# A change to a kernel

A Trainium2 kernel in raw Bass. Each change is traced through the code before it is run; then its result is given, and at the end why.

## The inputs

From the reference program:

~~~python
D_MODEL = 1024
BATCH = 1
SEQ = 512
DEPTH = 2
GRID_W = 64
CTX_LEN = 256
N_EVEN = (DEPTH + 1) // 2
N_ODD = DEPTH // 2
HEAD_DIM = 64
ATTN_HEADS = (D_MODEL // 2) // HEAD_DIM
ATTN_KV_HEADS = ATTN_HEADS // 4
ATTN_GROUP = ATTN_HEADS // ATTN_KV_HEADS
WINDOW = 128
ATTN_BLOCK = 128
ROPE_BASE = 10000.0
HGRN_EXPAND = 128
HGRN_WIDTH = D_MODEL // 2
HGRN_HEADS = HGRN_WIDTH // HGRN_EXPAND
HGRN_DK = HGRN_EXPAND
HGRN_DV = HGRN_EXPAND
CHUNK = 64
RET_HEADS = 4
RET_DK = D_MODEL // RET_HEADS
RET_DV = 2 * RET_DK
RET_BASE = 10000.0
FFN_HIDDEN = -(-8 * D_MODEL // (3 * 256)) * 256
A_Q = ATTN_HEADS * HEAD_DIM
A_KV = ATTN_KV_HEADS * HEAD_DIM
EVEN_PARTS = (('a_q', A_Q), ('a_k', A_KV), ('a_v', A_KV), ('b_q', HGRN_WIDTH), ('b_ff', HGRN_WIDTH),
              ('b_fb', HGRN_WIDTH), ('b_i', HGRN_WIDTH), ('b_g', HGRN_WIDTH))
EVEN_IN = A_Q + 2 * A_KV + 5 * HGRN_WIDTH
EVEN_OUT = A_Q + HGRN_HEADS * HGRN_DV
ODD_OUT = RET_HEADS * RET_DV
EPS = 1e-6
DEPTH_2 = 1
def setup_inputs(seed=0):
    out = dict(first_inputs(seed))
    for name, value in second_inputs(seed + 1).items():
        if name != "x":
            out[name + "_2"] = value
    return out
def setup_inputs(seed=0):
    import zlib
    import numpy as np
    out = dict(_drawn_inputs(seed))
    spreads = {}
    factors = {'norm_g': 4.55,
     'attn_qk_norm_g': 8.0,
     'attn_sink': 8.0,
     'hgrn_out_norm_g': 8.0,
     'hgrn_lb': 8.0,
     'norm_w_2': 7.304,
     'ada_b_2': 8.0,
     'a_log_2': 2.966,
     'dn_norm_w_2': 8.0,
     'final_norm_w_2': 2.786}
    for name, (base, spread) in spreads.items():
        noise = np.random.default_rng([zlib.crc32(name.encode()), seed]).standard_normal(out[name].shape)
        drawn = base * np.exp(spread * noise) if base else spread * noise
        out[name] = jnp.asarray(drawn.astype(out[name].dtype))
    for name, factor in factors.items():
        out[name] = (out[name] * factor).astype(out[name].dtype)
    return out
~~~

## The kernel

This version passes the check below. Parts that the changes do not touch are left out, as marked.

~~~python
from contextlib import ExitStack
import numpy as np
import concourse.bass as bass
from concourse import mybir
F32 = mybir.dt.float32
F32R = mybir.dt.float32r
U32 = mybir.dt.uint32
ALU = mybir.AluOpType
ACT = mybir.ActivationFunctionType
AX_X = mybir.AxisListType.X
P = 128
D = 1024
DC = D // P
LAT, CTX = 512, 256
TOK = LAT + CTX
EPS = 1e-6
FFN = 2816
HALF = FFN // P // 2
# ... lines 19 to 68 left out
    first = np.where((k >= P) & (k <= q + P), 0.0, NEG)
# ... lines 70 to 74 left out
    pair = np.zeros((P, 2, P), f)
# ... lines 76 to 79 left out
SMALL = {}
# ... lines 81 to 87 stand in the diff
STREAM = [("aq", 2, 8, 256), ("akv", 1, 8, 256), ("bq", 2, 8, 256),
          ("bg", 2, 8, 256), ("bf", 4, 8, 256), ("bi", 2, 8, 256), ("eo", 4, 8, 256)]
# ... lines 90 to 98 left out
SHARED = {"ckv0": ("rqk", 4), "ckv1": ("rv", 0)}
# ... lines 100 to 104 left out
        self.begun = False
# ... lines 106 to 124 left out
        self.free = joined
# ... lines 126 to 132 stand in the diff
        first = pairs
# ... lines 134 to 141 left out
def program(nc, io):
    plan = []
    for name, n, kc, nt in STREAM:
        src, first = SHARED.get(name, (name, 0))
        plan += [(io["w_" + src], first + t, kc * nt) for t in range(n)]
    shapes = {name: (n, kc, nt) for name, n, kc, nt in STREAM}
    ring = Ring(plan)
    room = Map(-(-nc.sbuf_base // 32) * 32, nc.sbuf_top // 32 * 32)
# ... lines 150 to 159 stand in the diff
        def stage_block():
            return nc.Block(no_gpsimd_drain=True)
        small = sb(top, "small", [P, SMALLS])
        ident = sb(top, "ident", [P, P])
        ones = sb(top, "ones", [P, P])
        stage = sb(top, "stage", [P, 2, SLOT])
        x_lat = sb(top, "x_lat", [P, DC, LAT])
        mods = sb(top, "mods", [P, 2, 48, 2])
        ada = sb(top, "ada", [P, 24])
        scale_of = sb(top, "scale_of", [P, 2, 2, 2, DC])
        scale_2 = sb(top, "scale_2", [P, DC])
        def cols(name):
            a, b = SMALL[name]
            return small[:, a:b]
        eps_col = cols("eps")
        small_loaded, loaded = sem("vectors_loaded"), sem("inputs_loaded")
# ... lines 176 to 185 left out
        def issue_next(sp, upto_tile):
            while ring.issued < min(upto_tile, len(plan)):
                src, index, words = plan[ring.issued]
                issue(sp, ring.issued % 2, ring.issued, src, index, words)
                ring.issued += 1
# ... lines 191 to 210 left out
        def counted_from(sems, first):
            again = id(sems) in used_before
            used_before.add(id(sems))
            if again or first:
                with stage_block() as block:
                    @block.vector
                    def _(dve):
                        for k, s in sems.items():
                            if again:
                                dve.sem_clear(s)
                            if k in first:
# ... lines 222 to 228 stand in the diff
            units_of = units if callable(units) else lambda t: units
            U = len(units_of(0))
            c0 = ring.unit
            with ExitStack() as scope:
# ... lines 233 to 244 left out
                def results(j):
                    return [acc[:, (c0 + j * U + u) % 2] for u in range(U)]
                def counts(t):
                    return lambda u: t * U + (c0 + u + 1)
                with stage_block() as block:
                    @block.sync
# ... lines 251 to 257 stand in the diff
                            slot = landed(act, t, j)
                            if not isinstance(t, int) or t >= 2:
                                act.wait_ge(unit_done, (t - 1) * U + c0)
                            nc.scalar.copy(w_hi[:, slot, 0:size], stage[:, slot, 0:size]).then_inc(hi_ready, 1)
                        if not begun:
                            round_hi(0, 0)
                        if made:
                            made["act"](act)
                        def body(t, j, last):
                            if not last:
                                round_hi(t + 1, 1 - j)
                            elif ahead:
# ... lines 270 to 276 stand in the diff
                            pool.wait_ge(hi_ready, t + (ring.split + 1))
                            if not isinstance(t, int) or t >= 2:
                                wait(pool, unit_done, (t - 1) * U + c0)
                            slot = slot_of(j)
                            nc.gpsimd.tensor_tensor(w_lo[:, slot, 0:size], stage[:, slot, 0:size],
                                                    w_hi[:, slot, 0:size].bitcast(F32), ALU.subtract)\
                                .then_inc(lo_ready, 1)
# ... lines 284 to 290 stand in the diff
                    def _(pe):
                        if made and made["pe"]:
                            made["pe"](pe)
                        def body(t, j, last):
                            hi = w_hi[:, slot_of(j), 0:words].rearrange("p (k n) -> p k n", k=kc)
                            lo = w_lo[:, slot_of(j), 0:words].rearrange("p (k n) -> p k n", k=kc)
                            for u, unit in enumerate(units_of(t)):
# ... lines 298 to 302 left out
                                for part in ("hi", "lo"):
# ... lines 304 to 306 left out
                                    for k in range(kc):
                                        if made and made["ready"] and part == "hi" and u == 0 and isinstance(t, int) and t == 0:
                                            pe.wait_ge(made["ready"], made["first"] + k + 1)
                                        for xi, x in enumerate((x_hi, x_lo) if part == "hi" else (x_hi,)):
# ... lines 311 to 317 left out
                                            else:
                                                mm = nc.tensor.matmul(out[:, 0, 0:unit[3]], x[:, k, unit[1]],
# ... lines 320 to 332 stand in the diff
        def share_weight_buffers(scope):
# ... lines 334 to 336 left out
            ring.buffers = [sb(scope, f"shared{shared_scopes[0]}_w_{part}", [P, 2, SLOT], F32R) for part in ("hi", "lo")]
            scope.callback(drop)
        shared_scopes = [0]
        ALL = [(0, LAT), (LAT, CTX)]
        ONLY_LAT = [(0, LAT)]
        def feature_units(segs, nt=256):
# ... lines 343 to 349 stand in the diff
            S = norm_sem
            done = {k: norm_done.get(k, 0) for k in S}
            def source(scope):
                squares = sb(scope, f"norm{n}_squares", [P, 2, T])
                rstd = sb(scope, f"norm{n}_rstd", [P, T])
# ... lines 355 to 360 stand in the diff
                        for s, m, _, _ in groups:
# ... lines 362 to 368 left out
                    for c in range(DC):
                        act.wait_ge(S["scaled"], done["scaled"] + c + 1)
                        for s, m, _, b in groups:
                            last = nc.scalar.activation(hi[:, c, s:s + m], scaled[:, c % 2, s:s + m],
# ... lines 373 to 378 stand in the diff
                            mm = nc.tensor.matmul(total[:, b, 0:m], ones[:], squares[:, c % 2, s:s + m],
# ... lines 380 to 385 stand in the diff
                    def low(c):
                        dve.wait_ge(S["hi"], done["hi"] + c + 1)
                        for s, m, _, b in groups:
                            last = nc.vector.scalar_tensor_tensor(
                                lo[:, c, s:s + m], scaled[:, c % 2, s:s + m], b(c),
                                hi[:, c, s:s + m].bitcast(F32), ALU.add, ALU.subtract)
                        last.then_inc(S["lo"], 1)
# ... lines 393 to 398 stand in the diff
                                ALU.mult, ALU.mult)
# ... lines 400 to 405 stand in the diff
                         ("lo", DC)):
# ... lines 407 to 409 left out
        cut_sem = {"hi": sem("cut_hi"), "lo": sem("cut_lo")}
        cut_done = [0]
        def cut(src, hi, lo, chunks):
            base = cut_done[0]
            cut_done[0] += chunks
            def source(scope):
                def of_act(act):
                    with act.Fori(0, chunks) as c:
                        nc.scalar.copy(hi[:, bass.ds(c, 1), :], src[:, bass.ds(c, 1), :]).then_inc(cut_sem["hi"], 1)
                def of_dve(dve):
                    with dve.Fori(0, chunks) as c:
                        dve.wait_ge(cut_sem["hi"], c + (base + 1))
                        nc.vector.tensor_tensor(lo[:, bass.ds(c, 1), :], src[:, bass.ds(c, 1), :],
                                                hi[:, bass.ds(c, 1), :].bitcast(F32), ALU.subtract)\
                            .then_inc(cut_sem["lo"], 1)
                return dict(act=of_act, pe=None, dve=of_dve, ready=cut_sem["lo"], first=base)
# ... lines 426 to 432 stand in the diff
            for half in (0, 1):
                base = ffn_done[0]
                ffn_done[0] += HALF
                with ExitStack() as scope:
                    h_hi = sb(scope, f"ffn{layer}{half}_hi", [P, HALF, T], F32R)
                    h_lo = sb(scope, f"ffn{layer}{half}_lo", [P, HALF, T], F32R)
                    with ExitStack() as inner:
# ... lines 440 to 448 left out
                                .then_inc(ffn_sem["hi"], 1)
                        def evac_dve(dve, t, j, count, res):
                            dve.wait_ge(unit_done, count(1))
                            dve.wait_ge(unit_free, count(0))
                            wait(dve, ffn_sem["lo"], t + base)
                            for b, (s, m) in enumerate(segs):
                                last = nc.vector.tensor_tensor(hidden[:, s:s + m], res[1][:, b, 0:m],
                                                               gate[:, s:s + m], ALU.mult)
                            last.then_inc(unit_free, 1)
                            dve.wait_ge(ffn_sem["hi"], t + (base + 1))
                            nc.vector.tensor_tensor(h_lo[:, bass.ds(t, 1), :],
                                                    hidden[:].rearrange("p (o n) -> p o n", o=1),
# ... lines 461 to 468 stand in the diff
                for u in range(per_tile):
                    dve.wait_ge(unit_done, count(u))
                    for b, (s, m) in enumerate(segs):
# ... lines 472 to 474 left out
                        last = nc.vector.scalar_tensor_tensor(
# ... lines 476 to 481 left out
        with stage_block() as block:
            @block.sync
            def _(sp):
                sp.dma_start(small[:], io["small"]).then_inc(small_loaded, 16)
                sp.dma_start(ident[:], io["ident"]).then_inc(loaded, 16)
            @block.vector
            def _(dve):
                for s in (unit_done, unit_free):
                    dve.sem_inc(s, ring.unit)
                for s in ffn_sem.values():
# ... lines 492 to 623 stand in the diff
        def gates_of(layer, which, v):
            m = 24 * which + 16
            return mods[:, layer, m:m + 8, v]
        def copy_units(buf, first, per_tile=2, func=ACT.Identity):
            def evac(act, t, j, count, res):
                for u in range(per_tile):
# ... lines 630 to 635 left out
                            res[u][:, b:b + 1, 0:m], func)
# ... lines 637 to 650 stand in the diff
        attend_sem = {}
        for k in attend_jobs + ("queries", "reciprocal", "normed", "out", "out_read", "log", "lse"):
            attend_sem[k] = sem("attend_" + k)
# ... lines 654 to 808 left out
        mixed_0 = sb(mix, "mixed_0", [P, DC, TOK])
# ... lines 810 to 816 stand in the diff
        v_pad = sb(attn, "v_pad", [P, 8, P])
        pad_ready = sem("pads_zeroed")
# ... lines 819 to 829 stand in the diff
            nc.scalar.copy(qk[:, 4, LAT:TOK], res[0][:, 1, 0:CTX]).then_inc(unit_free, 1)
            for b in range(6):
                act.wait_ge(unit_done, count(1 + b))
# ... lines 833 to 930 left out
                def _(sp):
                    sp.wait_ge(window_ready, 16)
                @block.vector
                def _(dve):
                    nc.vector.memset(q_zero[:], 0.0).then_inc(zeroed, 1)
# ... lines 936 to 966 left out
        def head_norm(tag, heads, per, width, out, gain=None, gate=None, within=False, each=None):
            S = counted_from(head_norm_sem, {})
            segs = [(s, min(512, width - s)) for s in range(0, width, 512)]
            def source(scope):
# ... lines 971 to 1003 left out
                def of_dve(dve):
                    for h in range(heads):
# ... lines 1006 to 1018 left out
                        if gate is not None:
                            dve.wait_ge(S["scaled"], h + 1)
                            for j in range(per):
                                last = nc.vector.tensor_tensor(out(h, j), out(h, j), gate(h, j), ALU.mult)
# ... lines 1023 to 1031 left out
                    def _(act):
                        made["act"](act)
                    @block.tensor
                    def _(pe):
                        made["pe"](pe)
                    @block.vector
                    def _(dve):
                        made["dve"](dve)
        gla = ExitStack()
# ... lines 1041 to 1052 stand in the diff
            def evac(act, t, j, count, res):
# ... lines 1054 to 1092 left out
                def _(sp):
                    sp.dma_start(tri64[:], io["tri64"]).then_inc(gs["tables"], 16)
                    sp.dma_start(restart, io["restart"]).then_inc(gs["tables"], 16)
# ... lines 1096 to 1214 left out
                def _(pool):
                    for n in range(JOBS):
                        pool.wait_ge(gs["k"], n + 1)
                        pool.wait_ge(gs["exp"], n + 1)
                        for scaled in (k_end, k_ref):
                            nc.gpsimd.tensor_tensor(scaled[:, n % 2, :], scaled[:, n % 2, :], gate_of(n), ALU.mult)\
                                .then_inc(gs["k_scaled"], 1)
# ... lines 1222 to 1290 left out
        with ExitStack() as scope:
# ... lines 1292 to 1298 stand in the diff
        v_tok = sb(ret_keys, "ret_v", [P, TOK // P, 2048])
# ... lines 1300 to 1321 left out
                def _(sp):
                    sp.dma_start(rope[:], io["retrope"]).then_inc(rope_loaded, 16)
                    sp.wait_ge(rope_loaded, 16)
# ... lines 1325 to 1350 left out
                def _(sp):
                    for h in range(RET_H):
                        if h >= 2:
                            sp.wait_ge(rs["decayed"], (h - 1) * KB)
                        sp.dma_start(table[:, h % 2, :], io["decay"][h]).then_inc(rs[f"table_{h % 2}"], 16)
# ... lines 1356 to 1392 left out
                def _(act):
                    for h in range(RET_H):
                        act.wait_ge(rs["mixed"], (h + 1) * KB)
                        for e in range(4):
                            last = nc.scalar.copy(ret_out(h, e), p_mixed[:, e, :])
                        last.then_inc(rs["mixed_read"], 1)
# ... lines 1399 to 1402 left out
        def gate_linear(name, x_hi, x_lo, buf, func, other=None, ahead=False, source=None):
# ... lines 1404 to 1438 left out
        with ExitStack() as scope:
# ... lines 1440 to 1446 stand in the diff
        norm_f = norm_split(x_only, [(0, LAT, lambda c: scale_2[:, c:c + 1], lambda c: ada[:, c:c + 1])], t_hi, t_lo)
# ... lines 1448 to 1501 left out
                def _(sp):
                    sp.wait_ge(dc["tables"], 32)
# ... lines 1504 to 1519 left out
                    nc.vector.tensor_tensor(a_in[:], ba[:, :, DN_H:2 * DN_H], per_head(cols("dt_bias")), ALU.add)\
# ... lines 1521 to 1543 left out
        def two_of(name, shape, count=2):
# ... lines 1545 to 1565 left out
                def _(dve):
                    for s in d.values():
                        dve.sem_clear(s)
# ... lines 1569 to 1605 left out
                        nc.vector.tensor_copy(v_copy[a][:], head(a, 2)).then_inc(d["small"], 1)
# ... lines 1607 to 1618 left out
                        nc.vector.tensor_copy(last_col[a][:], spread[:, P - 1:LAT:P]).then_inc(d["small"], 1)
# ... lines 1620 to 1629 left out
                        nc.vector.tensor_tensor(bg_col[a][:], bg_col[a][:], b_col[a][:], ALU.mult).then_inc(d["small"], 1)
# ... lines 1631 to 1805 left out
            def _(sp):
                sp.dma_start(near[:], io["near"]).then_inc(dil_tables, 16)
                sp.dma_start(dil[:], io["dil"]).then_inc(dil_tables, 16)
                sp.wait_ge(dil_tables, 32)
            @block.vector
            def _(dve):
                nc.vector.memset(qk_t[:, :, 0:P], 0.0)
                nc.vector.memset(v_t[:, 0, :], 0.0)
                nc.vector.memset(q_zero_t[:], 0.0).then_inc(dil_zeroed, 1)
# ... lines 1815 to 1864 left out
                def _(sp):
                    sp.dma_start(pair_of[:], io["pair"]).then_inc(gw["pair"], 16)
# ... lines 1867 to 1881 left out
                def _(act):
                    act.wait_ge(gw["shifted"], 1)
                    nc.scalar.activation(logs[:], logs[:], ACT.Exp).then_inc(gw["exp"], 1)
# ... lines 1885 to 1899 left out
                    nc.vector.tensor_tensor(top_log[:], logs[:, 0, :], logs[:, 1, :], ALU.add).then_inc(gw["sum"], 1)
                    dve.wait_ge(gw["sum"], 1)
                    nc.vector.tensor_tensor(top_log[:], top_log[:], logs[:, 2, :], ALU.add).then_inc(gw["sum"], 1)
# ... lines 1903 to 1938 left out
                def _(sp):
                    for c in range(0, DC, 2):
                        if c < DC - 2:
                            sp.wait_ge(chunk_ready, c + 2)
                        else:
                            sp.wait_ge(head_norm_sem["scaled"], 1)
                        sp.dma_start(io["y"][:, c:c + 2, :], x_lat[:, c:c + 2, :]).then_inc(stored, 16)
                    sp.wait_ge(stored, 16 * DC // 2)
                @block.scalar
                def _(act):
                    made["act"](act)
                @block.tensor
                def _(pe):
                    made["pe"](pe)
                @block.vector
                def _(dve):
                    made["dve"](dve)
def layout(inp):
# ... lines 1957 to 1959 left out
    def col(a):
        return a.reshape(-1, P).T
    def rows(a):
        return np.broadcast_to(a.reshape(1, -1), (P, a.size))
    def tiles(w, nt=256):
        k, n = w.shape
        w = w.reshape(k // P, P, n // nt, nt).transpose(2, 1, 0, 3)
        return np.ascontiguousarray(w).reshape(n // nt, P, -1)
# ... lines 1968 to 1970 left out
    parts = dict(
        mod_b=col(f["mod_b"].reshape(-1)), ada_b=col(f["ada_b_2"][0]), norm_g=col(f["norm_g"].reshape(-1)),
        norm_w=col(f["norm_w_2"][0]), final_w=col(f["final_norm_w_2"]),
        qk_g=np.tile(f["attn_qk_norm_g"][0].T, (2, 1)), sink=rows(f["attn_sink"][0]),
# ... lines 1975 to 1984 stand in the diff
    out["w_bq"], out["w_bf"] = tiles(w[:, 768:1280]), tiles(w[:, 1280:2304])
# ... lines 1986 to 1989 left out
    for layer in (0, 1):
# ... lines 1991 to 1993 left out
        for half in (0, 1):
# ... lines 1995 to 2013 left out
    io = {k[3:]: nc.dram_tensor(k, a.shape, mybir.dt.from_np(a.dtype), kind="ExternalInput").ap()
          for k, a in arrays.items()}
# ... lines 2016 to 2019 left out
~~~

## The check

Each version is built for the chip and then run in the instruction-level simulator with its race detector on. The run must end, and the outputs must be finite and agree with the reference within bounds. A version can fail by a data race, a semaphore race, a deadlock, NaN or inf, wrong values, a read of memory that it has not written, or a refusal by the build. The simulator fills memory that was never written with NaN and refuses most reads of bytes that still belong to an earlier tile. The race detector takes semaphore waits and drains, with what follows from them, as order. Queue order serves between TensorE's matmuls and transposes, except in the row-tile case below; on another engine it does not order a compute instruction's write after an earlier compute instruction's read, whatever the distance. It also counts as data races, when nothing orders them, two engines on one PSUM bank and 32-partition quadrant, reads included; two matmuls from different row tiles of one tiling mode into one bank and quadrant; and two Pool instructions in which different Q7 cores both read or both write the same 16 partitions, the cores being counted from each operand's start partition. A wait on an engine's compute instruction covers its earlier compute instructions. Most reads of SBUF or PSUM bytes last written under another tensor's name are refused, padding included.

## Change 1, to the kernel above

~~~diff
--- before.py
+++ after.py
@@ -81,7 +81,7 @@
 _at = 0
 for _name, _width in (("mod_b", 96), ("ada_b", 24), ("norm_g", 32), ("norm_w", 8), ("final_w", 8),
                       ("qk_g", 2), ("sink", 8), ("lb", 8), ("hgrn_g", 1), ("conv", 96), ("a_log", 8),
-                      ("dt_bias", 8), ("dn_w", 1), ("cond", 16), ("cond_2", 8), ("eps", 1)):
+                      ("dt_bias", 8), ("dn_w", 1), ("eps", 1)):
     SMALL[_name] = (_at, _at + _width)
     _at += _width
 SMALLS = _at
@@ -126,7 +126,11 @@
 def wait(eng, sem, count):
     if not isinstance(count, int) or count > 0:
         eng.wait_ge(sem, count)
-def over_tiles(eng, n, body, peel=0):
+def over_tiles(eng, n, body, peel=0, unrolled=False):
+    if unrolled:
+        for t in range(n):
+            body(t, t % 2, t == n - 1)
+        return
     pairs = (n - 1) // 2
     first = min(peel, pairs)
     if pairs - first == 1:
@@ -150,10 +154,12 @@
     with ExitStack() as top:
         def sem(name):
             return top.enter_context(nc.semaphore(name))
+        places = {}
         def sb(scope, name, shape, dtype=F32):
             size = -(-int(np.prod(shape[1:])) * 4 // 32) * 32
             at = room.take(size)
             scope.callback(room.give, at, size)
+            places[name] = at
             return nc.alloc_sbuf_tensor_at(name, shape, dtype, offset=at)
         def psum(scope, name, shape):
             return scope.enter_context(nc.psum_tensor(name, shape, F32))
@@ -222,7 +228,7 @@
                                 dve.sem_inc(s, first[k])
             return sems
         def linear(name, x_hi, x_lo, units, evac_act=None, evac_dve=None, source=None, ahead=False,
-                   loads=()):
+                   loads=(), side=None):
             n, kc, nt = shapes[name]
             assert plan[ring.tile][0] is io["w_" + SHARED.get(name, (name, 0))[0]]
             words = kc * nt
@@ -251,7 +257,12 @@
                     def _(sp):
                         for dst, table, ready in loads:
                             sp.dma_start(dst, io[table]).then_inc(ready, 16)
-                        issue_stage(sp, n)
+                        if side is None:
+                            issue_stage(sp, n)
+                        else:
+                            for t in range(n):
+                                issue_next(sp, ring.tile + t + 3)
+                                side["sp"](sp, t)
                     @block.scalar
                     def _(act):
                         def round_hi(t, j, size=words):
@@ -270,7 +281,7 @@
                                 round_hi(n, n % 2, next_words)
                             if evac_act:
                                 evac_act(act, t, j, counts(t), results(j))
-                        over_tiles(act, n, body)
+                        over_tiles(act, n, body, unrolled=side is not None)
                     @block.gpsimd
                     def _(pool):
                         def take_lo(t, j, size=words):
@@ -284,7 +295,7 @@
                         def body(t, j, last):
                             if not (begun and isinstance(t, int) and t == 0):
                                 take_lo(t, j)
-                        over_tiles(pool, n, body, peel=1 if begun else 0)
+                        over_tiles(pool, n, body, peel=1 if begun else 0, unrolled=side is not None)
                         if ahead:
                             take_lo(n, n % 2, next_words)
                     @block.tensor
@@ -320,13 +331,18 @@
                                                                       w[:, k, unit[2]:unit[2] + unit[3]],
                                                                       start=begin, stop=end)
                                 mm.then_inc(unit_done, 1)
-                        over_tiles(pe, n, body, peel=1 if made else 0)
+                        over_tiles(pe, n, body, peel=1 if made else 0, unrolled=side is not None)
                     @block.vector
                     def _(dve):
                         if made:
                             made["dve"](dve)
-                        if evac_dve:
-                            over_tiles(dve, n, lambda t, j, last: evac_dve(dve, t, j, counts(t), results(j)))
+                        def body(t, j, last):
+                            if side is not None:
+                                side["dve"](dve, t)
+                            if evac_dve:
+                                evac_dve(dve, t, j, counts(t), results(j))
+                        if evac_dve or side is not None:
+                            over_tiles(dve, n, body, unrolled=side is not None)
             ring.tile += n
             ring.split += n
             ring.unit += n * U
@@ -343,7 +359,7 @@
             return [("F", c, segs) for c in range(0, nt, P)]
         norm_sem = {k: sem("norm_" + k) for k in ("squares", "summed", "root", "rstd", "scaled", "hi", "lo")}
         norms = [0]
-        def norm_split(x_of, groups, hi, lo):
+        def norm_split(x_of, groups, hi, lo, inputs=(), scales=None):
             n = norms[0]
             norms[0] += 1
             T = sum(g[1] for g in groups)
@@ -355,6 +371,8 @@
                 scaled = squares
                 total = psum(scope, f"norm{n}_total", [P, 2, 512])
                 def of_act(act):
+                    for landed_sem, count in inputs:
+                        act.wait_ge(landed_sem, count)
                     for c in range(DC):
                         if c >= 2:
                             act.wait_ge(S["summed"], done["summed"] + c - 1)
@@ -373,6 +391,8 @@
                                                         ACT.Identity, bias=b(c))
                         last.then_inc(S["hi"], 1)
                 def of_pe(pe):
+                    for landed_sem, count in inputs:
+                        pe.wait_ge(landed_sem, count)
                     for c in range(DC):
                         pe.wait_ge(S["squares"], done["squares"] + c + 1)
                         for b, (s, m, _, _) in enumerate(groups):
@@ -380,6 +400,11 @@
                                                   start=c == 0, stop=c == DC - 1)
                         mm.then_inc(S["summed"], 1)
                 def of_dve(dve):
+                    if scales is not None:
+                        for landed_sem, count in inputs:
+                            dve.wait_ge(landed_sem, count)
+                        scales(dve, 0)
+                        scales(dve, 1)
                     dve.wait_ge(S["root"], done["root"] + 1)
                     nc.vector.reciprocal(rstd[:], rstd[:]).then_inc(S["rstd"], 1)
                     dve.wait_ge(S["rstd"], done["rstd"] + 1)
@@ -393,6 +418,8 @@
                     for c in range(DC):
                         if c >= 2:
                             dve.wait_ge(S["lo"], done["lo"] + c - 1)
+                        if scales is not None:
+                            dve.wait_ge(first_scaled, c + 1)
                         for s, m, a, _ in groups:
                             last = nc.vector.scalar_tensor_tensor(
                                 scaled[:, c % 2, s:s + m], x_of(c, s, m), a(c), rstd[:, s:s + m],
@@ -400,6 +427,8 @@
                         last.then_inc(S["scaled"], 1)
                         if c >= 1:
                             low(c - 1)
+                        if scales is not None:
+                            scales(dve, c + 2)
                     low(DC - 1)
                 return dict(act=of_act, pe=of_pe, dve=of_dve, ready=S["lo"], first=done["lo"])
             for k, m in (("squares", DC), ("summed", DC), ("root", 1), ("rstd", 1), ("scaled", DC), ("hi", DC),
@@ -426,7 +455,7 @@
             return source
         ffn_sem = {k: sem("ffn_" + k) for k in ("hi", "lo")}
         ffn_done = [1]
-        def feed_forward(layer, x_hi, x_lo, segs, residual, source):
+        def feed_forward(layer, x_hi, x_lo, segs, residual, source, in_side=None, out_side=()):
             T = sum(m for _, m in segs)
             weights = ExitStack()
             share_weight_buffers(weights)
@@ -461,8 +490,11 @@
                                                     h_hi[:, bass.ds(t, 1), :].bitcast(F32), ALU.subtract)\
                                 .then_inc(ffn_sem["lo"], 1)
                         linear(f"f{layer}i{half}", x_hi, x_lo, feature_units(segs), evac_act, evac_dve,
-                               source if half == 0 else None, ahead=True)
-                    linear(f"f{layer}o{half}", h_hi, h_lo, [("F", 0, segs)], None, residual, ahead=half == 0)
+                               source if half == 0 else None, ahead=True, side=in_side(inner) if in_side and half == 0 else None)
+                    with ExitStack() as inner:
+                        side = out_side[half](inner) if out_side else None
+                        linear(f"f{layer}o{half}", h_hi, h_lo, [("F", 0, segs)], None, residual, ahead=half == 0,
+                               side=side)
             weights.close()
         def add_residual(segs, gates, per_tile):
             def evac(dve, t, j, count, res):
@@ -492,132 +524,110 @@
                     dve.sem_inc(s, ffn_done[0])
                 dve.sem_inc(rope_turned, 1)
                 dve.sem_inc(silu_sem, 2)
-        QUAD = 4
-        quads, quads_main = 60 // QUAD, 48 // QUAD
-        SLOTS = 3
-        quad_landed = [sem(f"mod_weights_landed_{s}") for s in range(SLOTS)]
-        first_landed = sem("mod_first_pair_landed")
-        cond_ready, modded = sem("cond_ready"), sem("modulation_ready")
-        pair_hi, pair_lo, pair_summed = sem("mod_weights_hi"), sem("mod_weights_lo"), sem("mod_pair_summed")
-        rows_copied, cols_turned = sem("mod_rows_copied"), sem("mod_columns_turned")
-        with ExitStack() as scope:
-            cond = sb(scope, "cond_silu", [P, 24])
-            cond_hi = sb(scope, "cond_hi", [P, 24], F32R)
-            cond_lo = sb(scope, "cond_lo", [P, 24], F32R)
-            mod_w = sb(scope, "mod_weights", [P, SLOTS, QUAD, 2048])
-            mod_hi = sb(scope, "mod_weights_hi", [P, 2, 2, 2048], F32R)
-            mod_lo = sb(scope, "mod_weights_lo", [P, 2, 2, 2048], F32R)
-            rows = sb(scope, "mod_rows", [2, 2, QUAD * 256])
-            p_rows = psum(scope, "mod_p_rows", [P, 2, 2, 512])
-            mod_sum = psum(scope, "mod_sum", [P, 512])
+        MOD_SLOTS = 4
+        mod_bias = cols("mod_b")
+        mod_gain = cols("norm_g").rearrange("p (l w c) -> p l w c", l=2, w=2)
+        conds_landed, conds_ready = sem("conds_landed"), sem("conds_ready")
+        slot_landed = [sem(f"mod_slot_landed_{k}") for k in range(MOD_SLOTS)]
+        mod_summed, first_scaled = sem("mod_summed"), sem("mod_first_scaled")
+        mod_begun = dict(slots=[0] * MOD_SLOTS, sums=0, conds=0)
+        def modulation(tiles, conds, buffer, product):
+            slots = buffer.shape[1]
+            base, slot_base, conds_base = mod_begun["sums"], list(mod_begun["slots"]), mod_begun["conds"]
+            mod_begun["sums"] += sum(len(whos) for _, _, whos in tiles)
+            mod_begun["conds"] += 1
+            for n in range(len(tiles)):
+                mod_begun["slots"][n % slots] += 1
+            def sums_before(n):
+                return base + sum(len(whos) for _, _, whos in tiles[:n])
+            def load_conds(sp):
+                sp.dma_start(conds, io["conds"][:, 0:conds.shape[1], :]).then_inc(conds_landed, 16)
+            def silu_conds(act):
+                act.wait_ge(conds_landed, 16 * (conds_base + 1))
+                nc.scalar.activation(conds, conds, ACT.Silu).then_inc(conds_ready, 1)
+            def load(sp, n):
+                if n >= slots:
+                    sp.wait_ge(mod_summed, sums_before(n - slots + 1))
+                layer, m, _ = tiles[n]
+                sp.dma_start(buffer[:, n % slots, :], io["w_mod"][48 * layer + m])\
+                    .then_inc(slot_landed[n % slots], 16)
+            def sum_up(dve, n):
+                layer, m, whos = tiles[n]
+                if n == 0:
+                    dve.wait_ge(conds_ready, conds_base + 1)
+                dve.wait_ge(slot_landed[n % slots], 16 * (slot_base[n % slots] + n // slots + 1))
+                for i, v in enumerate(whos):
+                    wait(dve, mod_summed, sums_before(n) + i)
+                    if layer < 2:
+                        bias = mod_bias[:, 48 * layer + m:48 * layer + m + 1]
+                        out = mods[:, layer, m, v:v + 1]
+                    else:
+                        bias, out = cols("ada_b")[:, m:m + 1], ada[:, m:m + 1]
+                    nc.vector.tensor_tensor_reduce(product, buffer[:, n % slots, :], conds[:, v, :], 1.0, bias,
+                                                   ALU.mult, ALU.add, out).then_inc(mod_summed, 1)
+            def spread(first, count, over, then=None):
+                def part(t):
+                    return range(first + count * t // over, first + count * (t + 1) // over)
+                def of_sp(sp, t):
+                    for n in part(t):
+                        load(sp, n)
+                def of_dve(dve, t):
+                    for n in part(t):
+                        sum_up(dve, n)
+                    dve.wait_ge(mod_summed, sums_before(part(t).stop))
+                    if then is not None and t == over - 1:
+                        then(dve)
+                return dict(sp=of_sp, dve=of_dve)
+            return dict(load_conds=load_conds, silu_conds=silu_conds, load=load, sum_up=sum_up, spread=spread,
+                        sums_before=sums_before)
+        BOTH = (0, 1)
+        def first_mods(dve, c):
+            if c >= DC:
+                return
+            first_mod["sum_up"](dve, 2 * c)
+            first_mod["sum_up"](dve, 2 * c + 1)
+            dve.wait_ge(mod_summed, first_mod["sums_before"](2 * c + 2))
+            for v in range(2):
+                last = nc.vector.tensor_scalar(scale_of[:, 0, 0, v, c:c + 1], mods[:, 0, DC + c, v:v + 1], 1.0,
+                                               mod_gain[:, 0, 0, c:c + 1], ALU.add, ALU.mult)
+            last.then_inc(first_scaled, 1)
+        def begin_modulation(made):
             with stage_block() as block:
                 @block.sync
                 def _(sp):
-                    for q in range(quads):
-                        if q >= SLOTS:
-                            sp.wait_ge(pair_lo, 2 * (q - SLOTS) + 2)
-                        head = 2 if q == 0 else 0
-                        if head:
-                            sp.dma_start(mod_w[:, 0, 0:2, :], io["w_mod"][0:2].rearrange("o p n -> p o n"))\
-                                .then_inc(first_landed, 16)
-                        sp.dma_start(mod_w[:, q % SLOTS, head:, :],
-                                     io["w_mod"][q * QUAD + head:(q + 1) * QUAD].rearrange("o p n -> p o n"))\
-                            .then_inc(quad_landed[q % SLOTS], 16)
-                        if q == SLOTS - 1:
-                            for dst, src in ((ones, "ones"), (x_lat, "x")):
-                                sp.dma_start(dst[:], io[src]).then_inc(loaded, 16)
-                            issue_next(sp, 2)
+                    made["load_conds"](sp)
                 @block.scalar
                 def _(act):
-                    act.wait_ge(small_loaded, 16)
-                    a, b = SMALL["cond"][0], SMALL["cond_2"][1]
-                    nc.scalar.activation(cond[:], small[:, a:b], ACT.Silu).then_inc(cond_ready, 1)
-                    act.wait_ge(cond_ready, 1)
-                    nc.scalar.copy(cond_hi[:], cond[:]).then_inc(cond_ready, 1)
-                    def round_hi(pair):
-                        q, b = divmod(pair, 2)
-                        if pair == 0:
-                            act.wait_ge(first_landed, 16)
-                        else:
-                            act.wait_ge(quad_landed[q % SLOTS], 16 * (q // SLOTS + 1))
-                        if pair >= 2:
-                            act.wait_ge(pair_summed, pair - 1)
-                        nc.scalar.copy(mod_hi[:, b, :, :], mod_w[:, q % SLOTS, 2 * b:2 * b + 2, :]).then_inc(pair_hi, 1)
-                    def copy_rows(q):
-                        m = 2 if q < quads_main else 1
-                        act.wait_ge(pair_summed, 2 * q + 2)
-                        if q >= 2:
-                            act.wait_ge(cols_turned, q - 1)
-                        nc.scalar.copy(rows[0:m, q % 2, :].rearrange("p (b n) -> p b n", n=512),
-                                       p_rows[0:m, q % 2, :, :]).then_inc(rows_copied, 1)
-                    for q in range(quads):
-                        round_hi(2 * q)
-                        round_hi(2 * q + 1)
-                        if q >= 1:
-                            copy_rows(q - 1)
-                    copy_rows(quads - 1)
-                @block.tensor
-                def _(pe):
-                    pe.wait_ge(cond_ready, 3)
-                    def sum_quad(q):
-                        if q >= 2:
-                            pe.wait_ge(rows_copied, q - 1)
-                        m = 2 if q < quads_main else 1
-                        for b in range(2):
-                            pe.wait_ge(pair_hi, 2 * q + b + 1)
-                            for part, (c, w) in enumerate(((cond_hi, mod_hi), (cond_lo, mod_hi), (cond_hi, mod_lo))):
-                                if part == 2:
-                                    pe.wait_ge(pair_lo, 2 * q + b + 1)
-                                for k in range(DC):
-                                    who = c[:, k:16:8] if q < quads_main else c[:, 16 + k:17 + k]
-                                    mm = nc.tensor.matmul(p_rows[0:m, q % 2, b, :], who,
-                                                          w[:, b, :, k * 256:(k + 1) * 256],
-                                                          start=part == 0 and k == 0, stop=part == 2 and k == DC - 1)
-                            mm.then_inc(pair_summed, 1)
-                    def turn_quad(q):
-                        m = 2 if q < quads_main else 1
-                        at = 16 * q if q < quads_main else 16 * quads_main + 8 * (q - quads_main)
-                        if q == 0:
-                            pe.wait_ge(loaded, 48)
-                        pe.wait_ge(rows_copied, q + 1)
-                        for c in range(8):
-                            mm = nc.tensor.transpose(mod_sum[:, at + c * m:at + (c + 1) * m],
-                                                     rows[0:m, q % 2, c * P:(c + 1) * P], ident[0:m, 0:m])
-                        mm.then_inc(cols_turned, 1)
-                    for q in range(quads):
-                        sum_quad(q)
-                        if q >= 1:
-                            turn_quad(q - 1)
-                    turn_quad(quads - 1)
-                @block.vector
-                def _(dve):
-                    dve.wait_ge(cond_ready, 2)
-                    nc.vector.tensor_tensor(cond_lo[:], cond[:], cond_hi[:].bitcast(F32), ALU.subtract)\
-                        .then_inc(cond_ready, 1)
-                    for pair in range(2 * quads):
-                        q, b = divmod(pair, 2)
-                        dve.wait_ge(pair_hi, pair + 1)
-                        if pair >= 2:
-                            dve.wait_ge(pair_summed, pair - 1)
-                        nc.vector.tensor_tensor(mod_lo[:, b, :, :], mod_w[:, q % SLOTS, 2 * b:2 * b + 2, :],
-                                                mod_hi[:, b, :, :].bitcast(F32), ALU.subtract).then_inc(pair_lo, 1)
-                    dve.wait_ge(loaded, 48)
-                    dve.wait_ge(cols_turned, quads)
-                    a, b = SMALL["mod_b"]
-                    bias = small[:, a:b].rearrange("p (m o) -> p m o", o=1).broadcast_to([P, 96, 2])
-                    nc.vector.tensor_tensor(mods[:].rearrange("p l m v -> p (l m) v"),
-                                            mod_sum[:, 0:192].rearrange("p (m v) -> p m v", v=2), bias, ALU.add)
-                    nc.vector.tensor_tensor(ada[:], mod_sum[:, 192:216], cols("ada_b"), ALU.add).then_inc(modded, 1)
-                    dve.wait_ge(modded, 1)
-                    gain = cols("norm_g").rearrange("p (l w c) -> p l w c", l=2, w=2)
-                    for layer in range(2):
-                        for which in range(2):
-                            for v in range(2):
-                                m = 24 * which + 8
-                                nc.vector.scalar_tensor_tensor(
-                                    scale_of[:, layer, which, v, :], mods[:, layer, m:m + 8, v], 1.0,
-                                    gain[:, layer, which, :], ALU.add, ALU.mult)
-                    nc.vector.scalar_tensor_tensor(scale_2[:], ada[:, 8:16], 1.0, cols("norm_w"), ALU.add, ALU.mult)
+                    made["silu_conds"](act)
+        def scale_ffn(dve):
+            for v in range(2):
+                nc.vector.scalar_tensor_tensor(scale_of[:, 0, 1, v, :], mods[:, 0, 32:40, v], 1.0,
+                                               mod_gain[:, 0, 1, :], ALU.add, ALU.mult)
+        def scale_mixer_1(dve):
+            for v in range(2):
+                nc.vector.scalar_tensor_tensor(scale_of[:, 1, 0, v, :], mods[:, 1, 8:16, v], 1.0,
+                                               mod_gain[:, 1, 0, :], ALU.add, ALU.mult)
+        def scale_ffn_1(dve):
+            nc.vector.scalar_tensor_tensor(scale_of[:, 1, 1, 0, :], mods[:, 1, 32:40, 0], 1.0,
+                                           mod_gain[:, 1, 1, :], ALU.add, ALU.mult)
+        def scale_block_2(dve):
+            nc.vector.scalar_tensor_tensor(scale_2[:], ada[:, 8:16], 1.0, cols("norm_w"), ALU.add, ALU.mult)
+        def gates_and_next(scope):
+            tiles = [t for c in range(DC) for t in ((0, 40 + c, BOTH), (1, c, BOTH), (1, DC + c, BOTH))]
+            made = modulation(tiles, sb(scope, "conds_c", [P, 2, D])[:], sb(scope, "mod_slots_c", [P, 2, D]),
+                              psum(scope, "mod_product_c", [P, D])[:])
+            begin_modulation(made)
+            return made["spread"](0, len(tiles), DC, scale_mixer_1)
+        def rest_of_layer_1(scope):
+            made = modulation([(1, m, (0,)) for m in range(16, 48)], sb(scope, "conds_d", [P, 2, D])[:],
+                              sb(scope, "mod_slots_d", [P, 2, D]), psum(scope, "mod_product_d", [P, D])[:])
+            begin_modulation(made)
+            return made["spread"](0, 32, DC, scale_ffn_1)
+        def block_2(scope):
+            made = modulation([(2, m, (2,)) for m in range(24)], sb(scope, "conds_e", [P, 3, D])[:],
+                              sb(scope, "mod_slots_e", [P, 2, D]), psum(scope, "mod_product_e", [P, D])[:])
+            begin_modulation(made)
+            return made["spread"](0, 24, HALF, scale_block_2)
         def group(layer, which, v, first, tokens):
             return (first, tokens, lambda c: scale_of[:, layer, which, v, c:c + 1],
                     lambda c: mods[:, layer, 24 * which + c, v:v + 1])
@@ -637,14 +647,26 @@
                     last.then_inc(unit_free, 1)
             return evac
         mix = ExitStack()
+        first_scope = ExitStack()
+        first_mod = modulation([(0, m, BOTH) for c in range(DC) for m in (c, DC + c)],
+                               sb(first_scope, "conds_a", [P, 2, D])[:], sb(first_scope, "mod_slots_a", [P, MOD_SLOTS, D]),
+                               psum(first_scope, "mod_product_a", [P, D])[:])
         ctx_scope = ExitStack()
         x_ctx[0] = sb(ctx_scope, "x_ctx", [P, DC, CTX])
         ctx_loaded = sem("context_loaded")
         with stage_block() as block:
             @block.sync
             def _(sp):
+                first_mod["load_conds"](sp)
+                sp.dma_start(ones[:], io["ones"]).then_inc(loaded, 16)
+                sp.dma_start(x_lat[:], io["x"]).then_inc(loaded, 16)
                 sp.dma_start(x_ctx[0][:], io["ctx"]).then_inc(ctx_loaded, 16)
-                sp.wait_ge(ctx_loaded, 16)
+                for n in range(MOD_SLOTS):
+                    first_mod["load"](sp, n)
+                issue_next(sp, 2)
+            @block.scalar
+            def _(act):
+                first_mod["silu_conds"](act)
         def x_all(c, s, m):
             return x_lat[:, c, s:s + m] if s < LAT else x_ctx[0][:, c, s - LAT:s - LAT + m]
         attend_jobs = ("scores", "scores_read", "maximum", "exp", "turned", "turned_read", "mixed")
@@ -810,7 +832,8 @@
         normed_scope = ExitStack()
         n_hi = sb(normed_scope, "norm_a_hi", [P, DC, TOK], F32R)
         n_lo = sb(normed_scope, "norm_a_lo", [P, DC, TOK], F32R)
-        norm_a = norm_split(x_all, [group(0, 0, 0, 0, LAT), group(0, 0, 1, LAT, CTX)], n_hi, n_lo)
+        norm_a = norm_split(x_all, [group(0, 0, 0, 0, LAT), group(0, 0, 1, LAT, CTX)], n_hi, n_lo,
+                            [(loaded, 48), (ctx_loaded, 16)], first_mods)
         attn = ExitStack()
         qk = sb(attn, "qk", [P, 5, TOK])
         k_pad = sb(attn, "k_pad", [P, P + LAT + P + CTX])
@@ -819,11 +842,14 @@
         hn = {k: sem("headnorm_" + k) for k in ("tables", "squares", "summed", "root", "rstd", "normed", "rotated",
                                                "cosine", "sine", "done", "context")}
         window_ready = sem("window_loaded")
+        first_loads = dict(sp=lambda sp, t: [first_mod["load"](sp, n) for n in range(MOD_SLOTS, 2 * DC) if t == 0],
+                           dve=lambda dve, t: None)
+        linear("aq", n_hi, n_lo, feature_units(ALL), copy_units(qk, 0), source=norm_a, side=first_loads)
+        first_scope.close()
         axial = sb(attn, "axial", [P, 2, LAT])
         rotT = sb(attn, "rotT", [P, P])
         ones64 = sb(attn, "ones64", [P, P])
         window = sb(attn, "window", [P, 4, 3 * P])
-        linear("aq", n_hi, n_lo, feature_units(ALL), copy_units(qk, 0), source=norm_a)
         def evac_akv(act, t, j, count, res):
             act.wait_ge(unit_done, count(0))
             nc.scalar.copy(qk[:, 4, 0:LAT], res[0][:, 0, :])
@@ -1041,12 +1067,20 @@
         q_silu = sb(gla, "hgrn_q", [P, GLA_H, TOK])
         keep = sb(gla, "hgrn_forget", [P, 2 * GLA_H, TOK])
         i_tok = sb(gla, "hgrn_i", [P, TOK // P, 512])
+        mixer_mod = modulation([(0, m, BOTH) for m in range(16, 40)],
+                               nc.alloc_sbuf_tensor_at("conds_b", [P, 2, D], F32, offset=places["mixed_0"] + 4 * TOK * 4)[:],
+                               nc.alloc_sbuf_tensor_at("mod_slots_b", [P, 2, D], F32, offset=places["hgrn_i"]),
+                               nc.alloc_sbuf_tensor_at("mod_product_b", [P, D], F32, offset=places["hgrn_i"] + 2 * D * 4)[:])
+        begin_modulation(mixer_mod)
         g_silu = sb(gla, "hgrn_gate", [P, GLA_H, TOK])
         weights = ExitStack()
         share_weight_buffers(weights)
-        linear("bq", n_hi, n_lo, feature_units(ALL), copy_units(q_silu, 0, func=ACT.Silu), ahead=True)
-        linear("bg", n_hi, n_lo, feature_units(ALL), copy_units(g_silu, 0, func=ACT.Silu), ahead=True)
-        linear("bf", n_hi, n_lo, feature_units(ALL), copy_units(keep, 0, func=ACT.Sigmoid), ahead=True)
+        linear("bq", n_hi, n_lo, feature_units(ALL), copy_units(q_silu, 0, func=ACT.Silu), ahead=True,
+               side=mixer_mod["spread"](0, 6, 2))
+        linear("bg", n_hi, n_lo, feature_units(ALL), copy_units(g_silu, 0, func=ACT.Silu), ahead=True,
+               side=mixer_mod["spread"](6, 6, 2))
+        linear("bf", n_hi, n_lo, feature_units(ALL), copy_units(keep, 0, func=ACT.Sigmoid), ahead=True,
+               side=mixer_mod["spread"](12, 12, 4, scale_ffn))
         def token_units(blocks, nt=256):
             return [("T", slice(b * P, (b + 1) * P), 0, nt) for b in range(blocks)]
         def copy_token_units(buf, blocks, first=0):
@@ -1292,7 +1326,8 @@
             f_hi = sb(scope, "norm_b_hi", [P, DC, TOK], F32R)
             f_lo = sb(scope, "norm_b_lo", [P, DC, TOK], F32R)
             norm_b = norm_split(x_all, [group(0, 1, 0, 0, LAT), group(0, 1, 1, LAT, CTX)], f_hi, f_lo)
-            feed_forward(0, f_hi, f_lo, ALL, add_residual(ALL, [gates_of(0, 1, 0), gates_of(0, 1, 1)], 1), norm_b)
+            feed_forward(0, f_hi, f_lo, ALL, add_residual(ALL, [gates_of(0, 1, 0), gates_of(0, 1, 1)], 1), norm_b,
+                         None, [gates_and_next, rest_of_layer_1])
         ret = ExitStack()
         ret_keys = ExitStack()
         k_ctx1 = sb(ret_keys, "ret_k_ctx", [P, DC, CTX])
@@ -1440,7 +1475,7 @@
             f_hi = sb(scope, "norm_e_hi", [P, DC, LAT], F32R)
             f_lo = sb(scope, "norm_e_lo", [P, DC, LAT], F32R)
             norm_e = norm_split(x_only, [group(1, 1, 0, 0, LAT)], f_hi, f_lo)
-            feed_forward(1, f_hi, f_lo, ONLY_LAT, add_residual(ONLY_LAT, [gates_of(1, 1, 0)], 1), norm_e)
+            feed_forward(1, f_hi, f_lo, ONLY_LAT, add_residual(ONLY_LAT, [gates_of(1, 1, 0)], 1), norm_e, block_2)
         two = ExitStack()
         t_hi = sb(two, "norm_f_hi", [P, DC, LAT], F32R)
         t_lo = sb(two, "norm_f_lo", [P, DC, LAT], F32R)
@@ -1975,10 +2010,12 @@
         lb=col(f["hgrn_lb"].reshape(-1)), hgrn_g=f["hgrn_out_norm_g"][0].reshape(P, 1),
         conv=f["conv_w_2"][0].reshape(4, 24, P).transpose(2, 1, 0).reshape(P, 96),
         a_log=rows(f["a_log_2"][0]), dt_bias=rows(f["dt_bias_2"][0]), dn_w=f["dn_norm_w_2"][0].reshape(P, 1),
-        cond=np.concatenate([col(f["c"][0]), col(f["c_ctx"])], 1), cond_2=col(f["c_2"][0]),
         eps=np.full((P, 1), EPS, np.float32))
     out["small"] = np.concatenate([parts[k] for k in SMALL], axis=1)
-    out["w_mod"] = np.concatenate([tiles(f["mod_w"][0]), tiles(f["mod_w"][1]), tiles(f["ada_w_2"][0])])
+    out["w_mod"] = np.concatenate([np.ascontiguousarray(w.T).reshape(-1, P, D)
+                                   for w in (f["mod_w"][0], f["mod_w"][1], f["ada_w_2"][0])])
+    out["conds"] = np.ascontiguousarray(np.broadcast_to(
+        np.stack([f["c"][0], f["c_ctx"], f["c_2"][0]])[None], (P, 3, D)))
     w = f["even_w_in"][0]
     wq = w[:, 0:512].reshape(D, 2, 4, 64).transpose(0, 2, 1, 3).reshape(D, 512)
     out["w_aq"], out["w_akv"] = tiles(wq), tiles(w[:, 512:768])
~~~

### Trace

1. Hunks in order:
- `SMALL` loses `cond` and `cond_2`; columns of `small` shift.
- `over_tiles` gets `unrolled`; `sb` records `places`.
- `linear` gets `side`, with hooks on SP and DVE and Python-unrolled tile loops.
- `norm_split` gets `inputs` and `scales`; ACT, PE and DVE wait on `inputs`.
- `feed_forward` gets `in_side` and `out_side`.
- The PE modulation block goes. `modulation` replaces it: `conds`, weight slots, a product buffer, and semaphores `conds_landed`, `conds_ready`, `slot_landed[4]`, `mod_summed`, `first_scaled`.
- The context block now also loads conds, `ones`, `x_lat` and the first slots, without a closing wait.
- `norm_a`/`aq` use `first_mods` and `first_loads`; attention tables are allocated after `aq`.
- `conds_b`, `mod_slots_b` and `mod_product_b` alias `mixed_0` and `hgrn_i`; `bq`, `bg`, `bf` carry sides.
- The FFNs carry sides; `layout` changes `w_mod` and adds `conds`.

2. Layout. Each `w_mod` tile is [P, D] with row p = output channel, so the DVE dot product along D gives `mods[p]`. Layer 0 covers tiles 0..47, layer 1 covers 48..95 and layer 2 covers 96..119, matching `48 * layer + m`. `tensor_tensor_reduce` has two SBUF inputs starting at partition 0, an fp32 product, and a [P,1] bias as seed. PSUM is legal for a 4-byte DVE write.

3. Counts. `first_mod` has 16 tiles with two sums each. At n=0, `wait` with 0 is skipped; at n=1, i=0 it waits 2; at n=15, i=1 it waits 31. Every product write therefore waits for the previous one. Slots: n=4 loads after `mod_summed` ≥ 2, i.e. both sums of tile 0. Landing waits for slot 0 are 16, 32, 48, 64. After that `slot_base` = 4 for each slot, and `mixer_mod` waits 16*5 on slots 0 and 1. `conds_base` runs 0,1,2,3,4 in creation order, which is also run order. These close.

4. Can `aq` deadlock? SP at t=0 issues tile 2, which needs stage slot 0 split. ACT runs `round_hi(0, 0)` before `made["act"]`, and Pool follows `hi_ready`, so neither needs DVE. Then SP loads 4..15. DVE does `scales(dve, 0)` and `scales(dve, 1)` on tiles 0..3, already issued, and frees slots 0..3; `scales(dve, c + 2)` consumes the rest. Tile 3 waits only for tile 1 split, which follows the norm. No cycle.

5. Middle trip of `f0o0`, t=4. SP issues stage tile 6 after tile 4 is split; that needs `round_hi(4)` and so PE tiles 0..2, whose accumulators need only earlier evacuations. SP then loads 12..14; DVE sums them, waits, and evacuates using `mods[:, 0, 44, v]`, just written. Tile t=7 ends with n=23, and `scale_mixer_1` reads `mods[:, 1, 8:16]` after the wait. Closed. In `f1i0`, the 24 tiles over `HALF` = 11 start with range(0,2) and end with range(21,24).

6. PSUM in `aq`: the accumulator indexing shown suggests four banks, the norm total takes two and the product two, which is eight. The allocation line of `acc` is left out. DVE's product has banks of its own.

7. Aliases. `conds_b` starts at chunk 4 of `mixed_0` and takes 8192 of 12288 bytes. `mod_slots_b` takes 8192 and the product 4096, exactly the 12288 bytes of `hgrn_i`. Each new name is written before it is read: conds by DMA and Silu, slots by DMA. `bi` begins after the `bf` block, whose DVE side waits for all its sums. Closed on the printed lines.

8. Space at `f0o0`, printed buffers:
- base: small 1216 + ident 512 + ones 512 + stage 16384 + x_lat 16384 + mods 768 + ada 96 + scale_of 256 + scale_2 32 = 36160;
- shared weights 32768, x_ctx 8192, norm_b 49152, h 67584: running total 193856;
- conds_c and mod_slots_c 16384: 210240.

Against about 212,800 there is about 2,600 left. The GLA stage, unchanged in size by aliasing, stands at 212288, so the larger case is the old one. The hole left by `first_scope` is 24576 bytes, the size of `norm_b_hi`; the `Map` policy is left out. No refusal is shown.

9. The removed block and its waits. It contained `act.wait_ge(small_loaded, 16)`, whose effect reached PE and DVE through `cond_ready`. It also held `wait_ge(loaded, 48)`, now replaced by `inputs`; the context block's `ctx_loaded` wait is likewise replaced. Who waits on `small_loaded` now? The first block issues `sp.dma_start(small[:], io["small"]).then_inc(small_loaded, 16)` and its SP body ends after the `ident` DMA, with no wait. The context block has none. `norm_a` lists `[(loaded, 48), (ctx_loaded, 16)]`. `sum_up` waits `conds_ready`, `slot_landed` and `mod_summed`. No printed line of the new version waits on `small_loaded`.

10. Who reads `small` first? DVE at n=0, through `bias = mod_bias[:, 48 * layer + m:...]`, a view of `small`; then `mod_gain[:, 0, 0, c:c + 1]` in `first_mods`. `loaded` is raised by `ident`, `ones` and `x_lat`: three DMAs, 48 in total, none of them `small`. Does the end of the first block cover it? Other stages put `sp.wait_ge(rope_loaded, 16)` into SP before readers in a later block, which suits a block end that orders engines and not DMA completion.

11. Does `loaded` ≥ 48 imply that the earlier `small` DMA landed, both being issued by SP? The Trainium skill's DMA page says completion is not FIFO per issuing engine: data descriptors carry no barrier, and the DMAs may use different numbers of engines. Its only promised order is the DMA's own full semaphore. A strongly ordered increment covers earlier writes of its own SDMA engine, and three 128-partition loads on 16 engines might cover `small` physically; but the page gives the author only the semaphore wait. So the write of `small` and the DVE read of its `mod_b` columns stand unordered. The lines in the norm left out could hold a wait on ACT, but DVE's read in `scales(dve, 0)` precedes its wait on `root`.

12. Weighing. Counts, slots, aliases and progress hold. The one gap is the lost `small_loaded` wait, met at the first modulation sum. Timing would likely deliver `small` first, so values would be right; a detector that orders by semaphores would report a race between the DMA write and the DVE read. The remaining doubt is whether it credits the SP queue's later completions to earlier DMAs. The forecast is a data race.

Verdict before the run: it fails with a data race (chance of passing: 42 in 100).

### Result

The version passed the check.

## Why change 1 passed

A near version failed with a data race:

~~~text
RaceCondition: Single-core race (core 0)
WRITE(mod_product_a) without proper synchronization with prior op WRITE(mod_product_a) which is DVE instruction #1, but this WRITE is only synchronized with DVE instructions through #0.
[cut]
~~~

From that version to this one:

~~~diff
--- before.py
+++ after.py
@@ -557,5 +557,6 @@
                     dve.wait_ge(conds_ready, conds_base + 1)
                 dve.wait_ge(slot_landed[n % slots], 16 * (slot_base[n % slots] + n // slots + 1))
-                for v in whos:
+                for i, v in enumerate(whos):
+                    wait(dve, mod_summed, sums_before(n) + i)
                     if layer < 2:
                         bias = mod_bias[:, 48 * layer + m:48 * layer + m + 1]
~~~

The risk is the scratch `product`, which is `mod_product_a` in `first_mod` and which every `tensor_tensor_reduce` in its `sum_up` overwrites. `wait(dve, mod_summed, sums_before(n) + i)` keeps it right: each sum waits for all earlier sums, and each raises `mod_summed` by 1. In `first_mod` the second sum of tile 0 waits for 1 and the last, n=15 with i=1, for 31.

The near version has `for v in whos:` without that wait. Its message names two DVE writes of `mod_product_a`, the later "only synchronized with DVE instructions through #0"; likely these are the two sums of one tile. The deciding rule is the check's: on an engine other than TensorE, queue order is no order here, and a semaphore wait is.

The table `small` also holds. DVE passes `scales`' loop over `inputs`, so it waits for `loaded` at 48, raised by `ident`, `ones` and `x_lat`, all issued by SP after `small`. The full count of these later DMAs from the same issuer, over the same engines, likely carries `small` too. No run isolates this. The Trainium skill's DMA page adds that a semaphore increment lands only after every earlier write from that SDMA engine, and that 128-partition tiles use all 16. On the chip: not run.

The trace in hindsight. Step 11 went wrong. Step 9 had seen the missing `small_loaded` wait correctly; step 11 then concluded that the DMA write and the DVE read "stand unordered". It took the page's warning that completion is not FIFO per issuing engine as deciding, although that warning's example is an earlier k = 16 DMA followed by a k = 1 DMA. Here `small`, `ident`, `ones` and `x_lat` are all [P, ...] tiles, and `loaded` is awaited at its full 48. The step mentioned the strongly ordered increment and set it aside.

Step 12 repeated this as a forecast. The second fault the trace might have met, unordered product writes, was closed rightly in step 3.

Step 8's figure of 212288 bytes for the GLA stage comes with no addition, but it recounts from the printed shapes if `GLA_H` is 4: base 36160, shared weights 32768, `x_ctx` 8192, `norm_a` 49152, `mixed_0` 24576 and the four GLA buffers 61440. Its other sum, 210240 with about 2,600 left, recounts too; both take `SLOT` as 2048.

To carry over. When a change drops a DMA's own wait, check whether the reader still waits for the full count of later DMAs from the same issuer over the same engines; when it adds a scratch output reused by one Vector instruction after another, check that a semaphore wait or an explicit drain separates each pair of writes.
